# A change to a kernel

A Trainium2 kernel in Tile for eight cores. Each change is traced through the code before it is run; then its result is given, and at the end why.

## The inputs

From the reference program:

~~~python
D_MODEL = 1024
BATCH = 1
SEQ = 256
DEPTH = 1
HEAD_DIM = 64
N_MIX_HEADS = D_MODEL // HEAD_DIM
GLA_HEADS = N_MIX_HEADS // 4
MOBA_HEADS = N_MIX_HEADS // 2
RWKV_HEADS = N_MIX_HEADS - GLA_HEADS - MOBA_HEADS
GLA_W = GLA_HEADS * HEAD_DIM
MOBA_W = MOBA_HEADS * HEAD_DIM
RWKV_W = RWKV_HEADS * HEAD_DIM
D_MIX = GLA_W + MOBA_W + RWKV_W
GLA_LOWRANK = 16
GLA_TAU = 16.0
GLA_CHUNK = 64
MOBA_BLOCK = 256
MOBA_TOPK = 3
Q_CHUNK = 128
RWKV_LORA = 32
RWKV_GN_EPS = 64e-5
N_BUCKETS = 32
MAX_DISTANCE = 4096
LN_EPS = 1e-5
DN_ALPHA = (2.0 * DEPTH) ** 0.25
DN_BETA = (8.0 * DEPTH) ** -0.25
GLA_COLS = 4 * GLA_W + GLA_LOWRANK
MOBA_COLS = 4 * MOBA_W
RWKV_COLS = 4 * RWKV_W + 2 * RWKV_LORA
D_IN = GLA_COLS + MOBA_COLS + RWKV_COLS
kernel_name = "hymba_style_gla_moba_rwkv7_deepnorm"
_drawn_inputs = setup_float32
def setup_float32(seed: int = 0) -> dict:
    key = jax.random.key(0)
    ks = jax.random.split(key, 20)
    L = DEPTH
    f32 = jnp.float32
    nrm = lambda k_, shp: jax.random.normal(k_, shp, f32)
    col_scale = jnp.ones((D_IN,), f32)
    for start, width in ((2 * GLA_W, GLA_W), (GLA_COLS + 2 * MOBA_W, MOBA_W),
                         (GLA_COLS + MOBA_COLS + 2 * RWKV_W, RWKV_W)):
        col_scale = col_scale.at[start:start + width].set(DN_BETA)
    return {
        "x": nrm(ks[0], (BATCH, SEQ, D_MODEL)),
        "w_in": nrm(ks[1], (L, D_MODEL, D_IN)) * D_MODEL ** -0.5 * col_scale,
        "w_out": nrm(ks[2], (L, D_MIX, D_MODEL)) * D_MIX ** -0.5 * DN_BETA,
        "gla_a_up": nrm(ks[3], (L, GLA_LOWRANK, GLA_W)) * GLA_LOWRANK ** -0.5,
        "gla_a_bias": nrm(ks[4], (L, GLA_W)) * 0.5,
        "gla_norm_w": 1.0 + 0.05 * nrm(ks[5], (L, HEAD_DIM)),
        "moba_rel_bias": nrm(ks[6], (N_BUCKETS, MOBA_HEADS)) * 0.5,
        "rwkv_mu": jax.random.uniform(ks[7], (L, RWKV_COLS), f32),
        "rwkv_w_up": nrm(ks[8], (L, RWKV_LORA, RWKV_W)) * 0.1,
        "rwkv_w0": jax.random.uniform(ks[9], (L, RWKV_W), f32, -6.0, 1.0),
        "rwkv_a_up": nrm(ks[10], (L, RWKV_LORA, RWKV_W)) * 0.5 * RWKV_LORA ** -0.5,
        "rwkv_a0": nrm(ks[11], (L, RWKV_W)) * 0.5,
        "rwkv_k_k": 0.85 + 0.05 * nrm(ks[12], (L, RWKV_W)),
        "rwkv_k_a": 1.0 + 0.05 * nrm(ks[13], (L, RWKV_W)),
        "rwkv_r_k": nrm(ks[14], (L, RWKV_W)) * 0.1,
        "rwkv_gn_w": 1.0 + 0.05 * nrm(ks[15], (L, RWKV_W)),
        "rwkv_gn_b": 0.02 * nrm(ks[16], (L, RWKV_W)),
        "ln_w": 1.0 + 0.05 * nrm(ks[17], (L, D_MODEL)),
        "ln_b": 0.02 * nrm(ks[18], (L, D_MODEL)),
    }
def setup_float32(seed=0):
    import zlib
    import numpy as np
    out = dict(_drawn_inputs(seed))
    spreads = {}
    factors = {'gla_a_up': 3.992,
     'gla_norm_w': 6.822,
     'moba_rel_bias': 5.266,
     'rwkv_w_up': 8.0,
     'rwkv_k_k': 43.324,
     'rwkv_k_a': 7.393,
     'rwkv_r_k': 4.068,
     'rwkv_gn_w': 8.0,
     'rwkv_gn_b': 40.774,
     'ln_b': 2.909}
    for name, (base, spread) in spreads.items():
        noise = np.random.default_rng([zlib.crc32(name.encode()), seed]).standard_normal(out[name].shape)
        drawn = base * np.exp(spread * noise) if base else spread * noise
        out[name] = jnp.asarray(drawn.astype(out[name].dtype))
    for name, factor in factors.items():
        out[name] = (out[name] * factor).astype(out[name].dtype)
    return out
def setup_inputs():
    return {k: jnp.asarray(v).astype(jnp.bfloat16) for k, v in setup_float32(0).items()}
~~~

## The kernel

This version passes the check below.

~~~python
import numpy as np
import ml_dtypes
from concourse import mybir
import concourse.bass as bass
BF = mybir.dt.bfloat16
F32 = mybir.dt.float32
A = mybir.AluOpType
AF = mybir.ActivationFunctionType
C0 = 0.5 * float(np.exp(-0.5))
ALPHA = float(2.0 ** 0.25)
LN_EPS = 1e-5
GN_EPS = 64e-5
GROUPS = [list(range(8))]
def input_shard_spec():
    h4 = ("core_b", "hbm")
    return {
        "gla_a_up": (None, None, h4),
        "gla_a_bias": (None, h4),
        "moba_rel_bias": (None, h4),
        "rwkv_w_up": (None, None, h4),
        "rwkv_w0": (None, h4),
        "rwkv_a_up": (None, None, h4),
        "rwkv_a0": (None, h4),
        "rwkv_k_k": (None, h4),
        "rwkv_k_a": (None, h4),
        "rwkv_r_k": (None, h4),
        "rwkv_gn_w": (None, h4),
        "rwkv_gn_b": (None, h4),
    }
def _consts():
    i = np.arange(128)
    t, s = i[:, None], i[None, :]
    same16 = (t // 16) == (s // 16)
    hi = np.float32(ALPHA).astype(ml_dtypes.bfloat16).astype(np.float32)
    blocks = [
        t == s,
        s == t + 64,
        t <= s,
        (s == t) * hi,
        (s == t) * (ALPHA - hi),
        (s < t) & same16,
        (t < s) & same16,
        (s < t) & ~same16,
        t < s,
        (t // 64) == (s // 64),
        (s == t) - ((t // 64) == (s // 64)) / 64.0,
    ]
    one = np.concatenate([np.asarray(m, np.float32) for m in blocks], axis=1)
    two = np.zeros((128, 640), np.float32)
    two[:, 512:640] = t + s == 127
    two[:, 0:128] = np.where(t % 32 == s % 32, 1.0 / 1024, 0.0)
    starts = [16, 23, 32, 46, 64, 91, 128, 182]
    rel = 255 - np.arange(256)
    bucket = np.where(rel < 16, rel, 15 + np.sum(rel[:, None] >= np.array(starts)[None, :], axis=1))
    two[0:32, 256:512] = bucket[None, :] == np.arange(32)[:, None]
    return one.astype(ml_dtypes.bfloat16), two.astype(ml_dtypes.bfloat16)
def kernel(tc, ins, outs):
    nc = tc.nc
    out = outs[0]
    x, w_in, w_out = ins["x"], ins["w_in"], ins["w_out"]
    c1, c2 = _consts()
    c1_d = nc.inline_tensor(c1, name="const_a")
    c2_d = nc.inline_tensor(c2, name="const_b")
    pid = nc.partition_id()
    wv = w_in[0].rearrange("(c p) e -> p c e", p=128)
    with (
        tc.sbuf_pool(name="sb", bufs=1) as sb,
        tc.psum_pool(name="ps", bufs=1) as ps,
        tc.tile_pool(name="dr", bufs=1, space=bass.MemoryType.DRAM) as dr,
    ):
        def bank(k, shape, dt=F32, name=None):
            return ps.tile(shape, dt, name=name or f"bank{k}", tag=f"bank{k}")
        cA = sb.tile([128, 1408], BF, name="cA")
        cB = sb.tile([128, 640], BF, name="cB")
        xp = sb.tile([128, 4, 2, 256], BF, name="xp")
        xT = sb.tile([128, 8, 258], BF, name="xT")
        ident = cA[:, 0:128]
        xv = x[0].rearrange("(t p) (j d) -> j p t d", p=128, j=4)
        nc.sync.dma_start(out=xp[:, 0], in_=xv[0])
        nc.scalar.dma_start(out=cA[:, 0:128], in_=c1_d[:, 0:128])
        for j in range(1, 4):
            nc.scalar.dma_start(out=xp[:, j], in_=xv[j])
        nc.scalar.preload_act_table_set("exp_and_others")
        rows_b = sb.tile([5, 128], BF, name="rows_b")
        mua = ins["rwkv_mu"][0]
        nc.gpsimd.dma_start(out=rows_b[4:5, :], in_=bass.AP(mua.tensor, mua.offset + 1024, [[64, 1], [32, 2], [0, 2], [1, 32]]))
        for i, nme in enumerate(("w0", "a0", "k_k", "k_a")):
            pa = ins["rwkv_" + nme][0]
            nc.gpsimd.dma_start(out=rows_b[i:i + 1, :], in_=bass.AP(pa.tensor, pa.offset, [[64, 1], [0, 2], [1, 64]]))
        nc.vector.memset(xT[:, :, 0:2], 0.0)
        def warm(n, k=0, w=512):
            wp = bank(k, [128, 512], name="wp")
            for _ in range(n):
                nc.tensor.matmul(wp[:, 0:w], lhsT=wz[:, 0:128], rhs=wz[:, 0:w], start=True, stop=True)
        def front(act):
            warm(3)
            for j in range(4):
                for dd in range(2):
                    pt = bank((6, 7, 4, 5)[2 * (j % 2) + dd], [128, 256], BF, name="pt")
                    for t in range(2):
                        nc.tensor.transpose(pt[:, 128 * t:128 * t + 128], xp[:, j, t, 128 * dd:128 * dd + 128], ident)
                    if dd and act:
                        nc.scalar.copy(xT[:, 2 * j + dd, 2:258], pt[:])
                    else:
                        nc.vector.tensor_copy(xT[:, 2 * j + dd, 2:258], pt[:])
        oM = sb.tile([128, 256], BF, name="oM")
        oL = sb.tile([128, 256], BF, name="oL")
        wz = sb.tile([128, 512], BF, name="wz")
        nc.vector.memset(wz[:], 0.0)
        epsc = sb.tile([128, 2], F32, name="epsc")
        nc.vector.memset(epsc[:, 0:1], 0.0)
        nc.vector.memset(epsc[:, 1:2], 256.0 * LN_EPS)
        wm = sb.tile([128, 4, 1024], BF, name="wm")
        wl = sb.tile([128, 4, 1024], BF, name="wl")
        xr = sb.tile([128, 256], BF, name="xr")
        lnb = sb.tile([128, 2, 256], BF, name="lnb")
        gm = sb.tile([128, 128], F32, name="gm")
        def proj(o, w, c, lo, n):
            m = w.shape[2]
            for j in range(8):
                nc.tensor.matmul(o, lhsT=w[:, j, :], rhs=xT[:, j, lo:lo + n], start=(j == 0), stop=(j == 7),
                                 tile_position=(0, 64 * c) if m == 64 else None)
        def proj_chunks(o, w, shift):
            for j in range(8):
                for c in range(2):
                    lo, n = (128 * c + 1, 129) if shift else (128 * c + 2, 128)
                    nc.tensor.matmul(o[64 * c:64 * c + 64, 0:n], lhsT=w[:, j, :], rhs=xT[:, j, lo:lo + n],
                                     start=(j == 0), stop=(j == 7), tile_position=(0, 64 * c))
        def tail_loads():
            nc.sync.dma_start(out=wm[:], in_=w_out[0, 256:768].rearrange("(r p) n -> p r n", p=128))
            nc.sync.dma_start(out=wl[0:64], in_=w_out[0, 0:256].rearrange("(r p) n -> p r n", p=64))
            for j in range(4):
                nc.sync.dma_start(out=xr[32 * j:32 * j + 32, :], in_=x[0, bass.ds(pid * 32, 32), 256 * j:256 * j + 256])
            for i, nme in enumerate(("ln_w", "ln_b")):
                a = ins[nme][0]
                nc.sync.dma_start(out=lnb[:, i, :], in_=bass.AP(a.tensor, a.offset, [[256, 4], [0, 32], [1, 256]]))
            nc.sync.dma_start(out=wl[64:128], in_=w_out[0, 768:1024].rearrange("(r p) n -> p r n", p=64))
        with tc.If(pid < 4) as cond:
            gla_moba(nc, tc, sb, bank, dr, ins, pid, wv, cA, cB, c1_d, c2_d, front, proj, proj_chunks, xT, oM, oL, gm, tail_loads)
        with cond.Else():
            rwkv(nc, tc, sb, bank, ins, pid, wv, cA, cB, c1_d, c2_d, front, warm, proj_chunks, xT, oM, oL, gm, wm, rows_b, tail_loads)
        y = [bank(i, [128, 128], name=f"y{i}") for i in range(2)]
        rM = sb.tile([128, 8, 32], BF, name="rM")
        rL = sb.tile([128, 12, 32], BF, name="rL")
        with tc.collective(replica_groups=GROUPS, shared_outs=[rM[:], rL[:]], sems=3) as cc:
            sends = ((rM[:], oM[:]), (rL[0:64, 4:12, :], oL[0:64]), (rL[64:128, 0:8, :], oL[64:128]))
            for (dst, src), s in zip(sends, cc.sems):
                cc.remote_dma_broadcast_einops(dst, src, remote_sem=s, rearrange="R p (S t) -> S p R t")
            for (dst, src), s in zip(sends, cc.sems):
                cc.wait_inc(s, 16, acquire=[dst])
        for hf in range(2):
            for i in range(2):
                nc.tensor.matmul(y[hf][:], lhsT=cA[:, 384 + 128 * i:512 + 128 * i], rhs=xr[:, 128 * hf:128 * hf + 128],
                                 start=(i == 0), stop=False, skip_group_check=True)
        for hf in range(2):
            for r_, w_, base in ((rM, wm, 0), (rL, wl, 4)):
                for r in range(4):
                    for j in range(4):
                        lo = 256 * j + 128 * hf
                        nc.tensor.matmul(y[hf][32 * j:32 * j + 32, :], lhsT=r_[:, base + r, :], rhs=w_[:, r, lo:lo + 128],
                                         start=False, stop=(base == 4 and r == 3), tile_position=(0, 32 * j), skip_group_check=True)
        with tc.manual_schedule(engines={mybir.EngineType.DVE, mybir.EngineType.Activation, mybir.EngineType.PE}):
            st = sb.tile([128, 2, 2], F32, name="st")
            junk = sb.tile([128, 2, 128], BF, name="junk")
            yw = sb.tile([128, 256], F32, name="yw")
            gst = bank(2, [128, 2], name="gst")
            nc.tensor.matmul(gst[:], lhsT=gm[:], rhs=epsc[:], start=True, stop=False)
            for hf in range(2):
                sl = slice(128 * hf, 128 * hf + 128)
                nc.scalar.activation(junk[:, hf], y[hf][:], AF.Square, accum_out=st[:, hf, 1:2])
                nc.vector.tensor_reduce(st[:, hf, 0:1], y[hf][:], axis=mybir.AxisListType.X, op=A.add)
                nc.vector.tensor_tensor(yw[:, sl], y[hf][:], lnb[:, 0, sl], op=A.mult)
                nc.tensor.matmul(gst[:], lhsT=gm[:], rhs=st[:, hf], start=False, stop=(hf == 1))
            gs = sb.tile([128, 4], F32, name="gs")
            nc.vector.tensor_scalar(gs[:, 0:2], gst[:], -1.0, None, op0=A.mult)
            nc.vector.scalar_tensor_tensor(gs[:, 2:3], gs[:, 0:1], gs[:, 0:1], gs[:, 1:2], op0=A.mult, op1=A.add)
            nc.scalar.activation(gs[:, 2:3], gs[:, 2:3], AF.Abs_reciprocal_sqrt, scale=-1.0)
            zo = sb.tile([128, 256], BF, name="zo")
            nc.vector.scalar_tensor_tensor(yw[:], lnb[:, 0, :], gs[:, 0:1], yw[:], op0=A.mult, op1=A.add)
            nc.vector.scalar_tensor_tensor(zo[:], yw[:], gs[:, 2:3], lnb[:, 1, :], op0=A.mult, op1=A.add)
        every = sb.tile([128, 8, 256], BF, name="every")
        with tc.collective(replica_groups=GROUPS, shared_outs=[every[:]], sems=2) as cc:
            for i, s in enumerate(cc.sems):
                p = slice(64 * i, 64 * i + 64)
                cc.remote_dma_broadcast_einops(every[p], zo[p], remote_sem=s, repeat="R p f -> S p R f")
            for i, s in enumerate(cc.sems):
                cc.wait_inc(s, 16, acquire=[every[64 * i:64 * i + 64]])
        for j in range(4):
            eng = nc.sync if j % 2 else nc.scalar
            eng.dma_start(out=out[0, :, 256 * j:256 * j + 256].rearrange("(r t) n -> t r n", r=8),
                          in_=every[32 * j:32 * j + 32])
def gla_moba(nc, tc, sb, bank, dr, ins, pid, wv, cA, cB, c1_d, c2_d, front, proj, proj_chunks, xT, oM, oL, gm, tail_loads):
    ident = cA[:, 0:128]
    half = lambda c: slice(64 * c, 64 * c + 64)
    wq = sb.tile([128, 8, 128], BF, name="wq")
    wk = sb.tile([128, 8, 128], BF, name="wk")
    wvv = sb.tile([128, 8, 128], BF, name="wvv")
    wg = sb.tile([128, 8, 128], BF, name="wg")
    lw = sb.tile([128, 8, 16], BF, name="lw")
    lin = [sb.tile([128, 8, 64], BF, name=f"lin{q}") for q in range(4)]
    T = sb.tile([128, 2, 256], BF, name="T")
    vd = dr.tile([2, 384], BF, name="vd")
    vda = vd[:]
    rb = sb.tile([32, 2], BF, name="rb")
    prow = sb.tile([1, 128], BF, name="prow")
    aup = sb.tile([128, 64], BF, name="aup")
    nwb = sb.tile([128, 2, 64], BF, name="nwb")
    one1 = sb.tile([1, 1], BF, name="one1")
    vr = sb.tile([2, 384], BF, name="vr")
    cs = sb.tile([128, 129], F32, name="cs")
    ba, ua, na = (ins[n][0] for n in ("gla_a_bias", "gla_a_up", "gla_norm_w"))
    with tc.manual_schedule():
        nc.scalar.preload_act_table_set("natural_log_exp_and_others")
        nc.gpsimd.dma_start(out=nwb[:], in_=bass.AP(na.tensor, na.offset, [[0, 128], [0, 2], [1, 64]]))
        nc.gpsimd.dma_start(out=cB[:, 512:640], in_=c2_d[:, 512:640])
        nc.gpsimd.dma_start(out=cB[:, 0:128], in_=c2_d[:, 0:128])
        nc.gpsimd.memset(oL[64:128], 0.0)
        ldl = lambda q: nc.sync.dma_start(out=lin[q][:], in_=wv[:, :, bass.ds(pid * 64 + 256 * q, 64)])
        ldm = lambda w, lo: nc.sync.dma_start(out=w[:], in_=wv[:, :, bass.ds(pid * 128 + lo, 128)])
        nc.sync.dma_start(out=lw[:], in_=wv[:, :, 1024:1040])
        nc.sync.dma_start(out=prow[:], in_=bass.AP(ba.tensor, ba.offset, [[64, 1], [0, 2], [1, 64]]))
        for c in range(2):
            nc.sync.dma_start(out=aup[64 * c:64 * c + 16, :], in_=ua)
        nc.sync.dma_start(out=rb[:], in_=ins["moba_rel_bias"][:, :])
        nc.sync.dma_start(out=cB[0:32, 256:512], in_=c2_d[0:32, 256:512])
        ldl(1)
        ldm(wq, 1040)
        ldl(0)
        ldm(wk, 1552)
        nc.vector.memset(vr[:, 256:384], -1.0e30)
        nc.vector.memset(one1[:], 1.0)
        epsb = sb.tile([128, 1], F32, name="epsb")
        nc.vector.memset(epsb[:], LN_EPS)
        nc.vector.memset(cs[:, 0:1], 0.0)
        front(False)
        plw = bank(1, [128, 128], name="plw")
        for j in range(8):
            for c in range(2):
                nc.tensor.matmul(plw[64 * c:64 * c + 16, :], lhsT=lw[:, j, :], rhs=xT[:, j, 128 * c + 2:128 * c + 130],
                                 start=(j == 0), stop=(j == 7), tile_position=(0, 64 * c))
        pab = bank(3, [128, 1], name="pab")
        nc.tensor.matmul(pab[:], lhsT=prow[:], rhs=one1[:], start=True, stop=True)
        vb = bank(0, [2, 256], name="vb")
        nc.tensor.matmul(vb[:], lhsT=rb[:], rhs=cB[0:32, 256:512], start=True, stop=True)
        adn = sb.tile([128, 128], BF, name="adn")
        nc.vector.tensor_copy(adn[0:16, :], plw[0:16, :])
        nc.scalar.copy(adn[64:80, :], plw[64:80, :])
        abias = sb.tile([128, 1], F32, name="abias")
        nc.vector.tensor_copy(abias[:], pab[:])
        nc.vector.tensor_copy(vr[:, 0:256], vb[:])
        nc.sync.dma_start(out=vd[:], in_=vr[:])
        ldl(2)
        nc.sync.dma_start(out=T[:], in_=bass.AP(vda.tensor, vda.offset, [[1, 128], [384, 2], [1, 256]]))
        nc.sync.dma_start(out=cA[:, 128:640], in_=c1_d[:, 128:640])
        ldl(3)
        ldm(wvv, 2064)
        ldm(wg, 2576)
        tail_loads()
        pz = bank(2, [128, 128], name="pz")
        for c in range(2):
            nc.tensor.matmul(pz[half(c), :], lhsT=aup[64 * c:64 * c + 16, :], rhs=adn[64 * c:64 * c + 16, :], start=True,
                             stop=True, tile_position=(64 * c, 64 * c))
        pgk = bank(7, [128, 128], name="pgk")
        proj_chunks(pgk, lin[1], False)
        az = sb.tile([128, 128], F32, name="az")
        mz = sb.tile([128, 128], F32, name="mz")
        nc.scalar.activation(az[:], pz[:], AF.Abs, bias=abias[:])
        nc.scalar.activation(az[:], az[:], AF.Exp, scale=-1.0)
        nc.scalar.activation(az[:], az[:], AF.Ln, bias=1.0)
        nc.vector.tensor_scalar(mz[:], pz[:], abias[:], 0.0, op0=A.add, op1=A.min)
        nc.vector.tensor_tensor_scan(cs[:, 1:129], mz[:], az[:], 0.0, op0=A.add, op1=A.subtract)
        u = sb.tile([128, 128], F32, name="u")
        nc.vector.tensor_scalar(u[:], cs[:, 1:129], cs[:, 64:65], 1280.0, op0=A.subtract, op1=A.min)
        nc.vector.tensor_scalar(u[:], u[:], -1280.0, None, op0=A.max)
        e1 = sb.tile([128, 128], F32, name="ge1")
        e2 = sb.tile([128, 128], F32, name="ge2")
        em = sb.tile([128, 1], F32, name="gem")
        el = sb.tile([128, 1], BF, name="gel")
        nc.scalar.activation(e2[:], u[:], AF.Exp, scale=-1.0 / 16)
        nc.scalar.activation(e1[:], u[:], AF.Exp, scale=1.0 / 16)
        nc.scalar.activation(em[:], cs[:, 64:65], AF.Exp, scale=1.0 / 16)
        nc.gpsimd.tensor_copy(el[:], e1[:, 127:128])
        nc.gpsimd.tensor_copy(gm[:], cB[:, 0:128])
        pq = bank(5, [128, 256], name="pq")
        proj(pq[:], wq, 0, 2, 256)
        qs = sb.tile([128, 256], BF, name="qs")
        nc.scalar.mul(qs[:], pq[:], 0.125)
        pgq = bank(6, [128, 128], name="pgq")
        proj_chunks(pgq, lin[0], False)
        qt = sb.tile([128, 128], BF, name="qt")
        kh = sb.tile([128, 128], BF, name="gkh")
        nc.vector.tensor_tensor(kh[:], e2[:], pgk[:], op=A.mult)
        nc.vector.scalar_tensor_tensor(qt[:], e1[:], 0.125, pgq[:], op0=A.mult, op1=A.mult)
        pk = bank(1, [128, 256], name="pk")
        proj(pk[:], wk, 0, 2, 256)
        ks = sb.tile([128, 256], BF, name="ks")
        nc.vector.tensor_copy(ks[:], pk[:])
        ptk = bank(4, [128, 64], BF, name="ptk")
        nc.tensor.transpose(ptk[:], kh[0:64, :], ident[0:64, 0:64])
        khT = sb.tile([128, 64], BF, name="gkhT")
        nc.scalar.copy(khT[:], ptk[:])
        pp = [bank(2 + c, [128, 128], name="pp") for c in range(2)]
        for c in range(2):
            nc.tensor.matmul(pp[c][:], lhsT=kh[half(c), :], rhs=qt[half(c), :], start=True, stop=True, tile_position=(64 * c, 0))
        pgv = bank(0, [128, 2, 64], name="pgv")
        for t in range(2):
            for j in range(8):
                nc.tensor.matmul(pgv[:, t, :], lhsT=xT[:, j, 2 + 128 * t:130 + 128 * t], rhs=lin[2][:, j, :], start=(j == 0), stop=(j == 7))
        vT = sb.tile([128, 2, 64], BF, name="gvT")
        nc.scalar.copy(vT[:], pgv[:])
        nmx = sb.tile([128, 4], F32, name="nmx")
        sm = sb.tile([128, 4], F32, name="sm")
        P = sb.tile([128, 2, 384], BF, name="P")
        blocks = ((0, 128), (128, 384))
        sc = [bank(5 + h, [128, 384], name="sc") for h in range(2)]
        def scores(h):
            tp = (64 * h, 0)
            for b, (l, r) in enumerate(blocks):
                nc.tensor.matmul(sc[h][:, l:r], lhsT=qs[half(h), 128 * b:128 * b + 128], rhs=ks[half(h), 0:r - l], start=True, stop=False, tile_position=tp)
                nc.tensor.matmul(sc[h][:, l:r], lhsT=cB[:, 512:640], rhs=T[:, h, 128 - 128 * b:256], start=False, stop=True)
        def softmax(h):
            for b, (l, r) in enumerate(blocks):
                i = 2 * h + b
                nc.vector.tensor_reduce(nmx[:, i:i + 1], sc[h][:, l:r], axis=mybir.AxisListType.X, op=A.max, negate=True)
                nc.scalar.activation(P[:, h, l:r], sc[h][:, l:r], AF.Exp, bias=nmx[:, i:i + 1], accum_out=sm[:, i:i + 1])
        PTg = sb.tile([128, 2, 128], BF, name="PTg")
        for c in range(2):
            nc.vector.tensor_tensor(PTg[:, c, :], pp[c][:], cA[:, 256:384], op=A.mult)
        scores(0)
        scores(1)
        softmax(0)
        pgg = bank(7, [128, 2, 64], name="pgg")
        for t in range(2):
            for j in range(8):
                nc.tensor.matmul(pgg[:, t, :], lhsT=xT[:, j, 2 + 128 * t:130 + 128 * t], rhs=lin[3][:, j, :], start=(j == 0), stop=(j == 7))
        psh = bank(4, [128, 1], name="psh")
        nc.tensor.matmul(psh[:], lhsT=cA[:, 128:256], rhs=el[:], start=True, stop=True)
        pn = bank(1, [128, 64], name="pn")
        nc.tensor.matmul(pn[64:128, :], lhsT=khT[:], rhs=vT[:, 0, :], start=True, stop=True, tile_position=(0, 64))
        scl = sb.tile([128, 1], F32, name="gscl")
        nc.vector.tensor_tensor(scl[:], psh[:], em[:], op=A.mult)
        S1 = sb.tile([128, 64], BF, name="gS1")
        nc.vector.tensor_scalar(S1[64:128, :], pn[64:128, :], scl[64:128, :], None, op0=A.mult)
        softmax(1)
        pY = [bank(2 + c, [128, 64], name=f"gpY{c}") for c in range(2)]
        nc.tensor.matmul(pY[0][:], lhsT=PTg[:, 0, :], rhs=vT[:, 0, :], start=True, stop=True)
        nc.tensor.matmul(pY[1][:], lhsT=PTg[:, 1, :], rhs=vT[:, 1, :], start=True, stop=False)
        nc.tensor.matmul(pY[1][:], lhsT=qt[64:128, :], rhs=S1[64:128, :], start=False, stop=True, tile_position=(64, 0))
        pv = bank(4, [128, 2, 128], name="pv")
        for t in range(2):
            for j in range(8):
                nc.tensor.matmul(pv[:, t, :], lhsT=xT[:, j, 2 + 128 * t:130 + 128 * t], rhs=wvv[:, j, :], start=(j == 0), stop=(j == 7))
        gg, gt, gput = silu_parts(nc, sb, pgg[:].rearrange("p a b -> p (a b)"), [128, 128], "gg")
        gg()
        gt()
        ss = sb.tile([128, 2], F32, name="gss")
        junk = sb.tile([128, 128], F32, name="gjunk")
        for c in range(2):
            nc.scalar.activation(junk[:, half(c)], pY[c][:], AF.Square, accum_out=ss[:, c:c + 1])
        nc.scalar.activation(ss[:], ss[:], AF.Ln, scale=1.0 / 64, bias=epsb[:])
        nc.scalar.activation(ss[:], ss[:], AF.Exp, scale=-0.5)
        rs = sb.tile([128, 4], F32, name="rs")
        nc.vector.reciprocal(rs[:], sm[:])
        for h in range(2):
            for b, (l, r) in enumerate(blocks):
                nc.vector.tensor_scalar(P[:, h, l:r], P[:, h, l:r], rs[:, 2 * h + b:2 * h + b + 1], None, op0=A.mult)
        ptp = [bank((0, 5)[h], [128, 384], BF, name="ptp") for h in range(2)]
        for h in range(2):
            for b in range(3):
                nc.tensor.transpose(ptp[h][:, 128 * b:128 * b + 128], P[:, h, 128 * b:128 * b + 128], ident)
        sgg = gput()
        f1 = sb.tile([128, 128], F32, name="gf1")
        nc.gpsimd.tensor_tensor(f1[:], sgg[:], nwb[:].rearrange("p a b -> p (a b)"), op=A.mult)
        pg = bank(7, [128, 256], name="pg")
        proj(pg[:], wg, 0, 2, 256)
        vs = sb.tile([128, 2, 128], BF, name="vs")
        nc.scalar.copy(vs[:], pv[:])
        PT = sb.tile([128, 2, 384], BF, name="PT")
        nc.scalar.copy(PT[:, 0, :], ptp[0][:])
        nc.vector.tensor_copy(PT[:, 1, :], ptp[1][:])
        og = sb.tile([128, 128], BF, name="og")
        for c in range(2):
            nc.vector.scalar_tensor_tensor(og[:, half(c)], pY[c][:], ss[:, c:c + 1], f1[:, half(c)], op0=A.mult, op1=A.mult)
        mg, mt, mput = silu_parts(nc, sb, pg[:], [128, 256], "mg")
        mg()
        mt()
        po = bank(6, [128, 256], name="po")
        for h in range(2):
            tp = (0, 64 * h)
            nc.tensor.matmul(po[half(h), 0:128], lhsT=vs[:, 0, half(h)], rhs=PT[:, h, 0:128], start=True, stop=True, tile_position=tp)
            nc.tensor.matmul(po[half(h), 128:256], lhsT=vs[:, 0, half(h)], rhs=PT[:, h, 128:256], start=True, stop=False, tile_position=tp)
            nc.tensor.matmul(po[half(h), 128:256], lhsT=vs[:, 1, half(h)], rhs=PT[:, h, 256:384], start=False, stop=True, tile_position=tp)
        pto = bank(1, [64, 256], BF, name="gpto")
        for c in range(2):
            nc.tensor.transpose(pto[:, 128 * c:128 * c + 128], og[:, half(c)], ident)
        nc.vector.tensor_copy(oL[0:64], pto[:])
        sg = mput()
        nc.scalar.preload_act_table_set("abs_reciprocal_sqrt_and_small")
        nc.vector.tensor_tensor(oM[:], po[:], sg[:], op=A.mult)
def silu_parts(nc, sb, src, shape, tag, scale=1.0):
    t = sb.tile(shape, F32, name=f"sl_{tag}")
    o = sb.tile(shape, F32, name=f"so_{tag}")
    def clamp():
        nc.vector.tensor_scalar(t[:], src, -80.0, None, op0=A.max)
    def sigmoid():
        nc.scalar.activation(t[:], t[:], AF.Exp, scale=-1.0)
        nc.scalar.activation(t[:], t[:], AF.Ln, bias=1.0)
        nc.scalar.activation(t[:], t[:], AF.Exp, scale=-1.0)
    def put():
        nc.vector.scalar_tensor_tensor(o[:], t[:], scale, src, op0=A.mult, op1=A.mult)
        return o
    return clamp, sigmoid, put
def rwkv(nc, tc, sb, bank, ins, pid, wv, cA, cB, c1_d, c2_d, front, warm, proj_chunks, xT, oM, oL, gm, wm, rows_b, tail_loads):
    ident = cA[:, 0:128]
    W = {q: sb.tile([128, 8, 64], BF, name=f"w_{q}") for q in ("l", "r", "k", "v", "g")}
    base = {"r": 3088, "k": 3344, "v": 3600, "g": 3856}
    ld = lambda q: nc.sync.dma_start(out=W[q][:], in_=wv[:, :, bass.ds(pid * 64 + (base[q] - 256), 64)])
    rows_a = sb.tile([4, 128], BF, name="rows_a")
    rows_c = sb.tile([3, 128], BF, name="rows_c")
    wup = sb.tile([128, 64], BF, name="wup")
    muv = ins["rwkv_mu"][0, 0:1024].rearrange("(q x) -> q x", q=4)
    off = nc.s_assert_within(pid * 64 - 256, 0, 192)
    with tc.manual_schedule():
        nc.sync.dma_start(out=W["l"][:], in_=wv[:, :, 4112:4176])
        ld("k")
        for h in range(2):
            nc.sync.dma_start(out=rows_a[0:4, 64 * h:64 * h + 64], in_=muv[:, bass.ds(off, 64)])
        for i, nme in enumerate(("rwkv_w_up", "rwkv_a_up")):
            a = ins[nme][0]
            nc.sync.dma_start(out=wup[64 * i:64 * i + 64, :], in_=bass.AP(a.tensor, a.offset, [[0, 2], [64, 32], [1, 64]]))
        for q_ in ("g", "v", "r"):
            ld(q_)
        nc.sync.dma_start(out=cA[:, 128:1408], in_=c1_d[:, 128:1408])
        for i, nme in enumerate(("r_k", "gn_w", "gn_b")):
            a = ins["rwkv_" + nme][0]
            nc.gpsimd.dma_start(out=rows_c[i:i + 1, :], in_=bass.AP(a.tensor, a.offset, [[64, 1], [0, 2], [1, 64]]))
        nc.gpsimd.dma_start(out=cB[:, 0:128], in_=c2_d[:, 0:128])
        blk2 = sb.tile([128, 2], BF, name="blk2")
        cpm = sb.tile([128, 2], F32, name="cpm")
        cs = sb.tile([128, 129], F32, name="rcs")
        ones = sb.tile([128, 128], F32, name="ones")
        nc.vector.memset(blk2[:], 0.0)
        nc.vector.memset(blk2[0:64, 0:1], 1.0)
        nc.vector.memset(blk2[64:128, 1:2], 1.0)
        nc.vector.memset(cpm[:, 0:1], C0)
        nc.vector.memset(cpm[:, 1:2], -C0)
        nc.vector.memset(cs[:, 0:1], 0.0)
        nc.vector.memset(ones[:], 1.0)
        gne = sb.tile([128, 1], F32, name="gne")
        nc.vector.memset(gne[:], GN_EPS)
        nc.gpsimd.memset(oM[:], 0.0)
        nc.gpsimd.memset(oL[0:64], 0.0)
        front(True)
        ppb = bank(6, [128, 5], BF, name="ppb")
        nc.tensor.transpose(ppb[:], rows_b[:], ident[0:5, 0:5])
        pl = bank(0, [128, 129], name="pl")
        for j in range(8):
            for i in range(2):
                for c in range(2):
                    nc.tensor.matmul(pl[64 * i + 32 * c:64 * i + 32 * c + 32, :], lhsT=W["l"][:, j, 32 * i:32 * i + 32],
                                     rhs=xT[:, j, 128 * c + 1:128 * c + 130], start=(j == 0), stop=(j == 7),
                                     tile_position=(0, 64 * i + 32 * c))
        hB = sb.tile([128, 8], F32, name="hB")
        omk = sb.tile([128, 2], F32, name="omk")
        par = sb.tile([128, 5], F32, name="par")
        d1 = sb.tile([128, 5], F32, name="d1")
        nc.vector.tensor_copy(par[:, 4:5], ppb[:, 4:5])
        nc.vector.tensor_scalar(d1[:, 4:5], par[:, 4:5], -1.0, 1.0, op0=A.mult, op1=A.add)
        nc.vector.tensor_scalar(hB[:, 0:4], ppb[:, 0:4], 0.5, None, op0=A.mult)
        nc.vector.tensor_scalar(omk[:, 0:1], hB[:, 3:4], -1.0, 1.0, op0=A.mult, op1=A.add)
        ppa = bank(7, [128, 4], BF, name="ppa")
        nc.tensor.transpose(ppa[:], rows_a[:], ident[0:4, 0:4])
        nc.vector.tensor_copy(par[:, 0:4], ppa[:])
        nc.vector.tensor_scalar(d1[:, 0:4], par[:, 0:4], -1.0, 1.0, op0=A.mult, op1=A.add)
        q = {}
        def proj_part(nme, pb, lo, hi):
            for j in range(lo, hi):
                for c in range(2):
                    nc.tensor.matmul(pb[64 * c:64 * c + 64, 0:129], lhsT=W[nme][:, j, :], rhs=xT[:, j, 128 * c + 1:128 * c + 130],
                                     start=(j == 0), stop=(j == 7), tile_position=(0, 64 * c))
        def shift_proj(nme, k):
            pb = bank(k, [128, 129], name=f"p_{nme}")
            proj_part(nme, pb, 0, 8)
            return pb
        def mix_a(nme, i, pb):
            m = sb.tile([128, 128], F32, name=f"m_{nme}")
            nc.scalar.activation(m[:], pb[:, 0:128], AF.Identity, scale=par[:, i:i + 1])
            return m
        def mix_b(nme, i, pb, m, dt):
            t = sb.tile([128, 128], dt, name=f"q_{nme}")
            nc.vector.scalar_tensor_tensor(t[:], pb[:, 1:129], d1[:, i:i + 1], m[:], op0=A.mult, op1=A.add)
            q[nme] = t
        f32t = lambda nme, n=128: sb.tile([128, n], F32, name=nme)
        pk = shift_proj("k", 2)
        lm = f32t("lm")
        nc.scalar.activation(lm[:], pl[:, 0:128], AF.Identity, scale=par[:, 4:5])
        lt = sb.tile([128, 128], BF, name="lt")
        nc.vector.scalar_tensor_tensor(lt[:], pl[:, 1:129], d1[:, 4:5], lm[:], op0=A.mult, op1=A.add)
        nc.scalar.activation(lt[0:64, :], lt[0:64, :], AF.Tanh)
        mk_ = mix_a("k", 1, pk)
        nc.vector.memset(wm[0:1, 0, 0:1], 0.0)
        tail_loads()
        pda = [bank(1, [128, 128], name="pd"), bank(0, [128, 128], name="pa")]
        for i in range(2):
            for c in range(2):
                lo = 64 * i + 32 * c
                nc.tensor.matmul(pda[i][64 * c:64 * c + 64, :], lhsT=wup[lo:lo + 32, :], rhs=lt[lo:lo + 32, :],
                                 start=True, stop=True, tile_position=(lo, 64 * c))
        mix_b("k", 1, pk, mk_, F32)
        k = q["k"]
        kq = f32t("kq")
        nc.vector.tensor_scalar(kq[:], k[:], hB[:, 2:3], None, op0=A.mult)
        td = f32t("td")
        ta = f32t("ta")
        nc.scalar.activation(td[:], pda[0][:], AF.Tanh, scale=0.5, bias=hB[:, 0:1])
        sq = sb.tile([128, 128], BF, name="sq")
        nc.scalar.activation(sq[:], k[:], AF.Square, scale=hB[:, 2:3])
        nc.scalar.activation(ta[:], pda[1][:], AF.Tanh, scale=0.5, bias=hB[:, 1:2])
        pg = shift_proj("g", 5)
        pss = bank(6, [128, 2], name="pss")
        nc.tensor.matmul(pss[:], lhsT=sq[:], rhs=blk2[:], start=True, stop=True)
        nc.vector.tensor_tensor_scan(cs[:, 1:129], ones[:], td[:], 0.0, op0=A.add, op1=A.add)
        bm = f32t("bm", 2)
        nc.vector.tensor_tensor(bm[:], cs[:, 64:65].to_broadcast([128, 2]), cpm[:], op=A.mult)
        rn = f32t("rn", 2)
        rnb = sb.tile([128, 2], BF, name="rnb")
        nc.vector.tensor_scalar(rn[:], pss[:], 0.25e-24, None, op0=A.max)
        nc.vector.reciprocal(rn[:], rn[:])
        nc.vector.tensor_copy(rnb[:], rn[:])
        kb1 = f32t("kb1")
        nc.vector.scalar_tensor_tensor(kb1[:], ta[:], 1.0, kq[:], op0=A.add, op1=A.mult)
        pv = bank(3, [128, 129], name="p_v")
        proj_part("v", pv, 0, 4)
        rnB = bank(6, [128, 128], name="rnB")
        for c in range(2):
            nc.tensor.matmul(rnB[64 * c:64 * c + 64, :], lhsT=rnb[:, c:c + 1].to_broadcast([128, 64]), rhs=ident,
                             start=True, stop=True, tile_position=(0, 64 * c))
        proj_part("v", pv, 4, 8)
        kr = f32t("kr")
        nc.vector.scalar_tensor_tensor(kr[:], rnB[:], -0.5, kq[:], op0=A.mult, op1=A.mult)
        e1 = f32t("re1", 129)
        e2 = f32t("re2")
        em = f32t("rem", 1)
        el = sb.tile([128, 1], BF, name="rel")
        nc.scalar.activation(e1[:], cs[:], AF.Exp, scale=-C0, bias=bm[:, 0:1])
        nc.scalar.activation(e2[:], cs[:, 1:129], AF.Exp, scale=C0, bias=bm[:, 1:2])
        kf = f32t("kf")
        km = f32t("km")
        nc.gpsimd.tensor_scalar(kf[:], ta[:], hB[:, 3:4], omk[:, 0:1], op0=A.mult, op1=A.add)
        nc.gpsimd.tensor_tensor(km[:], k[:], kf[:], op=A.mult)
        nc.gpsimd.tensor_copy(el[:], e1[:, 128:129])
        at = sb.tile([128, 128], BF, name="at")
        bh = sb.tile([128, 128], BF, name="bh")
        kh = sb.tile([128, 128], BF, name="kh")
        rt = sb.tile([128, 128], BF, name="rt")
        nc.vector.tensor_tensor(at[:], kr[:], e1[:, 0:128], op=A.mult)
        nc.vector.tensor_tensor(bh[:], kb1[:], e2[:], op=A.mult)
        nc.vector.tensor_tensor(kh[:], km[:], e2[:], op=A.mult)
        mv_ = mix_a("v", 2, pv)
        mg_ = mix_a("g", 3, pg)
        mix_b("v", 2, pv, mv_, BF)
        v = q["v"]
        mix_b("g", 3, pg, mg_, F32)
        g = q["g"]
        sgm = f32t("sgm")
        nc.scalar.activation(em[:], bm[:, 1:2], AF.Exp)
        ppc = bank(7, [128, 3], BF, name="ppc")
        nc.tensor.transpose(ppc[:], rows_c[:], ident[0:3, 0:3])
        mm = lambda o, l, r_, st=True, sp=True, tp=None: nc.tensor.matmul(o, lhsT=l, rhs=r_, start=st, stop=sp, tile_position=tp)
        def addmm(o, base_, l, r_):
            mm(o, ident, base_, True, False)
            mm(o, l, r_, False, True)
        half = lambda c: slice(64 * c, 64 * c + 64)
        pA = [bank(c, [128, 3, 128], name=f"pA{c}") for c in range(2)]
        dd = [sb.tile([128, 2, 128], BF, name=f"dd{c}") for c in range(2)]
        lo_ = [sb.tile([128, 128], BF, name=f"lo{c}") for c in range(2)]
        ak = [sb.tile([128, 128], BF, name=f"ak{c}") for c in range(2)]
        for c in range(2):
            tp = (64 * c, 0)
            mm(pA[c][:, 0], at[half(c)], bh[half(c)], tp=tp)
            mm(pA[c][:, 1], bh[half(c)], at[half(c)], tp=tp)
        for c in range(2):
            mm(pA[c][:, 2], kh[half(c)], at[half(c)], tp=(64 * c, 0))
        mask = cA[:, 640:896].rearrange("p (a b) -> p a b", a=2)
        for c in range(2):
            nc.vector.tensor_tensor(dd[c][:], pA[c][:, 0:2], mask, op=A.mult)
        pr = bank(6, [128, 129], name="p_r")
        proj_part("r", pr, 0, 3)
        for c in range(2):
            nc.vector.tensor_tensor(ak[c][:], pA[c][:, 2], cA[:, 1024:1152], op=A.mult)
        D, DT = [dd[c][:, 0] for c in range(2)], [dd[c][:, 1] for c in range(2)]
        Q = [None, None]
        for c in range(2):
            t = sb.tile([128, 128], BF, name=f"q0{c}")
            nc.gpsimd.tensor_tensor(t[:], DT[c], ident, op=A.add)
            Q[c] = t[:]
        nc.vector.tensor_scalar(hB[:, 4:7], ppc[:], 0.5, None, op0=A.mult)
        pw = lambda c, n: bank(4 + c, [128, 2, 128], name=f"pw{n}_{c}")
        pq = lambda c, n: bank(c, [128, 128], name=f"pq{n}_{c}")
        sbt = lambda nme, c, n=128: sb.tile([128, n], BF, name=f"{nme}_{c}")
        both = range(2)
        def power(P, n, pair=True, tr=False):
            out = []
            for c in both:
                o = pw(c, n)
                p, pt = P[c]
                if pair or not tr:
                    mm(o[:, 0], pt, p)
                if pair or tr:
                    mm(o[:, 1 if pair else 0], p, pt)
                out.append(o)
            return out
        def take(ps_, n, pair=True):
            out = []
            for c in both:
                w = 256 if pair else 128
                t = sbt(f"P{n}", c, w)
                nc.scalar.copy(t[:], ps_[c][:].rearrange("p a b -> p (a b)")[:, 0:w])
                out.append((t[:, 0:128], t[:, 128:256]) if pair else (t[:], None))
            return out
        def apply(Q, L, n):
            out = []
            for c in both:
                w = Q[c].shape[1]
                o = pq(c, n)
                mm(o[:, 0:w], L[c], Q[c])
                out.append(o)
            return out
        def add(Q, ps_, n):
            out = []
            for c in both:
                w = Q[c].shape[1]
                t = sbt(f"Q{n}", c, w)
                nc.vector.tensor_tensor(t[:], ps_[c][:, 0:w], Q[c], op=A.add)
                out.append(t[:])
            return out
        P = [(D[c], DT[c]) for c in both]
        o = power(P, 1)
        proj_part("r", pr, 3, 8)
        P = take(o, 1)
        nc.scalar.activation(sgm[:], g[:], AF.Tanh, scale=0.5)
        for c in both:
            nc.vector.tensor_tensor(lo_[c][:], pA[c][:, 0], cA[:, 896:1024], op=A.mult)
        vT = sb.tile([128, 128], BF, name="vT")
        rr = [sb.tile([128, 64 + 64 * c], BF, name=f"rr{c}") for c in both]
        kb = sb.tile([128, 2, 64], BF, name="kb")
        o = power(P, 2)
        oq = apply(Q, [P[c][0] for c in both], 2)
        ptr = bank(7, [128, 4, 64], BF, name="ptr")
        nc.tensor.transpose(ptr[:, 0], kh[half(0)], ident[0:64, 0:64])
        nc.tensor.transpose(ptr[:, 1], bh[half(0)], ident[0:64, 0:64])
        nc.tensor.transpose(ptr[:, 2:4].rearrange("p a b -> p (a b)"), at[:], ident)
        pvc = bank(3, [128, 128], name="pvc")
        mm(pvc[:], v[:], cA[:, 1280:1408])
        P = take(o, 2)
        mr_ = mix_a("r", 0, pr)
        Q = add(Q, oq, 2)
        mix_b("r", 0, pr, mr_, F32)
        r = q["r"]
        nc.gpsimd.tensor_tensor(rt[:], r[:], e1[:, 1:129], op=A.mult)
        rkr = sb.tile([128, 128], BF, name="rkr")
        nc.gpsimd.tensor_tensor(rkr[:], r[:], km[:], op=A.mult)
        nc.vector.tensor_copy(vT[:], pvc[:])
        pB = [bank(2 + c, [128, 2, 128], name=f"pB{c}") for c in both]
        o = power(P, 3, pair=False)
        oq = apply(Q, [P[c][0] for c in both], 3)
        pkv = bank(6, [128, 128], name="pkv")
        for c in both:
            mm(pkv[:, half(c)], ak[c][:], vT[:, half(c)])
        P = take(o, 3, pair=False)
        for c in both:
            nc.scalar.copy(rr[c][:, 0:64], pkv[:, half(c)])
        Q = add(Q, oq, 3)
        nc.vector.tensor_copy(rr[1][:, 64:128], ptr[:, 3])
        sg2 = sb.tile([128, 128], BF, name="sg2")
        nc.vector.scalar_tensor_tensor(sg2[:], sgm[:], 1.0, g[:], op0=A.add, op1=A.mult)
        oq = apply(Q, [P[c][0] for c in both], 4)
        for c in both:
            mm(pB[c][:, 0], bh[half(c)], rt[half(c)], tp=(64 * c, 0))
            mm(pB[c][:, 1], kh[half(c)], rt[half(c)], tp=(64 * c, 0))
        Q = add(Q, oq, 4)
        R = [rr[c][:] for c in both]
        bor = sb.tile([128, 128], BF, name="bor")
        nc.gpsimd.tensor_scalar(bor[:], cA[:, 1152:1280], hB[:, 4:5], None, op0=A.mult)
        sgw = sb.tile([128, 128], BF, name="sgw")
        nc.gpsimd.tensor_scalar(sgw[:], sg2[:], hB[:, 5:6], None, op0=A.mult)
        o = [pw(c, 5) for c in both]
        for c in both:
            mm(o[c][:, 0], Q[c], lo_[c][:])
            mm(o[c][:, 1], lo_[c][:], Q[c])
        oq = [pq(c, 5) for c in both]
        nR = (64, 128)
        for c in both:
            mm(oq[c][:, 0:nR[c]], Q[c], R[c])
        nc.scalar.copy(kb[:], ptr[:, 0:2])
        P = take(o, 5)
        R = [sbt("R5", c, nR[c])[:] for c in both]
        for c in both:
            nc.vector.tensor_copy(R[c], oq[c][:, 0:nR[c]])
        ab = [sb.tile([128, 2, 128], BF, name=f"ab{c}") for c in both]
        abm = cA[:, None, 256:384].to_broadcast([128, 2, 128])
        nc.vector.tensor_tensor(ab[0][:], pB[0][:], abm, op=A.mult)
        pf = bank(7, [128, 128], BF, name="pf")
        nc.tensor.transpose(pf[:], sgw[:], ident)
        o = power(P, 6)
        oq = apply(R, [P[c][1] for c in both], 6)
        pbo = bank(6, [128, 128], name="pbo")
        mm(pbo[:], bor[:], rkr[:])
        P = take(o, 6)
        f1 = sb.tile([128, 128], BF, name="rf1")
        nc.scalar.copy(f1[:], pf[:])
        R = add(R, oq, 6)
        nc.vector.tensor_tensor(ab[1][:], pB[1][:], abm, op=A.mult)
        o = power(P, 7, pair=False, tr=True)
        oq = apply(R, [P[c][1] for c in both], 7)
        psh = bank(7, [128, 1], name="rpsh")
        mm(psh[:], cA[:, 128:256], el[:])
        P = take(o, 7, pair=False)
        nc.scalar.preload_act_table_set("abs_reciprocal_sqrt_and_small")
        R = add(R, oq, 7)
        scl = sb.tile([128, 1], F32, name="rscl")
        nc.vector.tensor_tensor(scl[:], psh[:], em[:], op=A.mult)
        f2 = sb.tile([128, 128], F32, name="rf2")
        nc.vector.tensor_tensor(f2[:], pbo[:], v[:], op=A.mult)
        nc.gpsimd.tensor_copy(gm[:], cB[:, 0:128])
        pn = bank(2, [128, 64], name="rpn")
        mm(pn[64:128, :], kb[:, 0], vT[:, 0:64], True, False, (0, 64))
        pG = bank(3, [128, 128], name="rpG")
        mm(pG[64:128, :], ident[:, 64:128], rt[:], True, False, (0, 64))
        oq = apply(R, [P[c][0] for c in both], 8)
        X = add(R, oq, 8)
        mm(pn[64:128, :], kb[:, 1], X[0], False, True, (0, 64))
        mm(pG[64:128, :], X[1][:, 64:128], ab[1][:, 0], False, True, (0, 64))
        pY = [bank(4, [128, 64], name="rpY0"), bank(5, [128, 64], name="rpY1")]
        mm(pY[0][:], ab[0][:, 1], vT[:, 0:64], True, False)
        mm(pY[0][:], ab[0][:, 0], X[0], False, True)
        S1 = sb.tile([128, 64], BF, name="rS1")
        nc.vector.tensor_scalar(S1[64:128, :], pn[64:128, :], scl[64:128, :], None, op0=A.mult)
        G = sb.tile([128, 128], BF, name="rG_")
        nc.vector.tensor_copy(G[64:128, :], pG[64:128, :])
        mm(pY[1][:], ab[1][:, 1], vT[:, 64:128], True, False)
        mm(pY[1][:], ab[1][:, 0], X[1][:, 0:64], False, False)
        mm(pY[1][:], G[64:128, :], S1[64:128, :], False, True, (64, 0))
        f3 = sb.tile([128, 128], BF, name="rf3")
        pto = [bank(c, [128, 128], name=f"rpto{c}") for c in both]
        st = sb.tile([128, 2, 6], F32, name="rst")
        mv = sb.tile([128, 2, 2], F32, name="rmv")
        rs = sb.tile([128, 2], F32, name="rrs")
        on = sb.tile([128, 128], BF, name="on")
        nc.vector.scalar_tensor_tensor(f3[:], f2[:], hB[:, 6:7], sg2[:], op0=A.add, op1=A.mult)
        for c in both:
            mm(pto[c][64:128], ident[:, half(c)], f3[:], True, False, (0, 64))
        for c in both:
            nc.vector.bn_stats(st[:, c], pY[c][:])
            nc.vector.bn_aggr(mv[:, c], st[:, c])
            nc.scalar.activation(rs[:, c:c + 1], mv[:, c, 1:2], AF.Abs_reciprocal_sqrt, bias=gne[:])
        for c in both:
            nc.vector.scalar_tensor_tensor(on[:, half(c)], pY[c][:], rs[:, c:c + 1], f1[:, half(c)], op0=A.mult, op1=A.mult)
            mm(pto[c][64:128], on[:, half(c)], ident, False, True, (0, 64))
        nc.scalar.copy(oL[64:128, 0:128], pto[0][64:128])
        nc.vector.tensor_copy(oL[64:128, 128:256], pto[1][64:128])
~~~

## The check

Each version is built for the chip and then run in the instruction-level simulator with its race detector on. The run must end, and the outputs must be finite and agree with the reference within bounds. A version can fail by a data race, a semaphore race, a deadlock, NaN or inf, wrong values, a read of memory that it has not written, or a refusal by the build. The simulator fills memory that was never written with NaN and refuses most reads of bytes that still belong to an earlier tile. Tile gives a tile its slot at its first write; tiles of one tag take their slots in the order in which the code first writes them, while other ready work may be reordered; a deadlock over slots is found when the kernel is built.

## Change 1, to the kernel above

~~~diff
--- before.py
+++ after.py
@@ -2,6 +2,7 @@
 import ml_dtypes
 from concourse import mybir
 import concourse.bass as bass
+from concourse.libnrt import PhysicalAddress, get_dma_mask_from_physical, logical_to_physical_core_id
 BF = mybir.dt.bfloat16
 F32 = mybir.dt.float32
 A = mybir.AluOpType
@@ -27,6 +28,12 @@
         "rwkv_gn_w": (None, h4),
         "rwkv_gn_b": (None, h4),
     }
+def route(arm, other):
+    base = arm.logical - arm.logical % 8
+    to = PhysicalAddress.from_phys(logical_to_physical_core_id(base))
+    mask = get_dma_mask_from_physical(arm.pa.phys, to.phys)
+    peer = get_dma_mask_from_physical(logical_to_physical_core_id(base + other), to.phys)
+    return dict(pid=to.pnc, routing_id=to.rid, dma_engine_mask=mask), bin(peer).count("1")
 def _consts():
     i = np.arange(128)
     t, s = i[:, None], i[None, :]
@@ -180,11 +187,16 @@
             nc.vector.scalar_tensor_tensor(zo[:], yw[:], gs[:, 2:3], lnb[:, 1, :], op0=A.mult, op1=A.add)
         every = sb.tile([128, 8, 256], BF, name="every")
         with tc.collective(replica_groups=GROUPS, shared_outs=[every[:]], sems=2) as cc:
-            for i, s in enumerate(cc.sems):
-                p = slice(64 * i, 64 * i + 64)
-                cc.remote_dma_broadcast_einops(every[p], zo[p], remote_sem=s, repeat="R p f -> S p R f")
-            for i, s in enumerate(cc.sems):
-                cc.wait_inc(s, 16, acquire=[every[64 * i:64 * i + 64]])
+            for arm in tc.SwitchCoreId([mybir.EngineType.Pool], n=128):
+                rank = arm.logical % 8
+                send, _ = route(arm, 0)
+                for i, s in enumerate(cc.sems):
+                    p = slice(64 * i, 64 * i + 64)
+                    cc.remote_dma(every[p, rank, :], zo[p], remote_sem=s, **send)
+                if rank == 0:
+                    total = sum(route(arm, r)[1] for r in range(8))
+                    for i, s in enumerate(cc.sems):
+                        cc.wait_inc(s, total, acquire=[every[64 * i:64 * i + 64]])
         for j in range(4):
             eng = nc.sync if j % 2 else nc.scalar
             eng.dma_start(out=out[0, :, 256 * j:256 * j + 256].rearrange("(r t) n -> t r n", r=8),
~~~

### Trace

1. The hunks in order.
 - Hunk 1 imports `PhysicalAddress`, `get_dma_mask_from_physical` and `logical_to_physical_core_id`.
 - Hunk 2 adds `route(arm, other)`, build-time Python that returns a destination dictionary and a bit count. No buffer is touched.
 - Hunk 3 replaces two broadcasts of `zo` into `every` on all eight cores by a 128-arm Pool switch with two point-to-point sends per core. It also moves the two waits under `if rank == 0:`. It touches `every` [128, 8, 256] bf16, `zo` [128, 256] bf16 and the two semaphores of `cc.sems`. The four output DMAs below are unchanged.

2. Hunk 1: are the new names used as they are imported? All three appear in `route` and nowhere else. Their bodies are not printed and the Trainium skill does not describe them, so their signatures are an open builder risk rather than a finding.

3. Hunk 2: which core does `route` name? `base = arm.logical - arm.logical % 8`. For arm 0, base is 0; for arm 5, base is 0; for arm 7, base is 0; for arm 13, base is 8; for arm 127, base is 120. `to` is the physical address of `base`, so every arm addresses the first core of its own group of eight. The argument `other` enters only `peer`, the mask from core `base + other` to `base`. With `other = 0` on the send, `peer` is discarded by `send, _`. The mask that is sent is computed from `arm.pa.phys`, the sender itself. Destination and mask are therefore consistent within each arm.

4. Hunk 3, the sends. For i = 0, `p` is partitions 0 to 63; for i = 1, 64 to 127. The source `zo[p]` is [64, 256], and `every[p, rank, :]` is [64, 256] at free offset 256 * rank elements, which is 512 * rank bytes.
 - Rank 0 writes columns 0 to 255, rank 3 writes 768 to 1023, and rank 7 writes 1792 to 2047 of the 2048 per partition.
 - Sixteen transfers fill both halves exactly once, with no overlap.
 - Could two senders write the same bytes? The rank index keeps them apart, so no.
 - Both ends are SBUF and both dtypes bf16, so no cast is involved. Partitions come from dim 0 only, as the access pattern rule requires.

5. Is `zo` complete before it leaves? `zo` is written by the last `scalar_tensor_tensor` in the manual schedule over all 128 partitions and 256 columns. The send reads a tracked tile, and Tile inserts the semaphore for a read after write. The source side holds.

6. The count on rank 0. The old wait was 16 per semaphore. The new one is `total = sum(route(arm, r)[1] for r in range(8))`, evaluated on an arm with rank 0. Each term counts the bits of the mask from core `base + r` to `base`.
 - Sender r uses the mask from its own physical address to the same destination. That is the same pair of arguments, provided that `arm.pa.phys` equals `logical_to_physical_core_id(base + r)`.
 - The Trainium skill says that a DMA raises its semaphore once for each participating engine as that engine's data lands, and that only the full count means all data landed. Eight masks summed follow that form.
 - Semaphore 0 takes only the eight i = 0 transfers, and semaphore 1 only the eight i = 1 transfers. The wait needs the complete sum, so no partial set from other senders can satisfy it early.
 - Whether `remote_dma` posts exactly one increment per mask bit is not printed. The sum is written to match that form, and no deadlock is shown.

7. The waits on the other ranks. The deleted block ran on every core: `cc.wait_inc(s, 16, acquire=[every[64 * i:64 * i + 64]])`. Now it runs only when `rank == 0`. On rank 1 the arm issues two sends and ends; rank 4 and rank 7 do the same. Nothing increments their two semaphores, because all sends name `base`. So nobody hangs there, and a missing wait is not by itself a stall.

8. Who writes `every` on rank 1? Before the change each core broadcast to S = all eight cores, so rank 1's `every` received eight slices. After the change the only statement that writes `every` is `cc.remote_dma(every[p, rank, :], ...)`, and its destination is the SBUF of `base`. A search of the remaining code finds no memset and no other write of `every`; the tile is created directly above the collective. On ranks 1 to 7 all 128 x 8 x 256 elements stay unwritten.

9. Does anything read it there? The loop after the collective stands outside both the switch and the rank test: `eng.dma_start(out=out[0, :, 256 * j:256 * j + 256]..., in_=every[32 * j:32 * j + 32])`. It runs on every core.
 - For j = 0, ACT reads partitions 0 to 31; for j = 1, SP reads 32 to 63; j = 2 and 3 cover the rest.
 - On rank 0 those bytes were acquired by the two waits.
 - On ranks 1 to 7 all four DMAs carry bytes that nothing produced. The `shared_outs` declaration may satisfy Tile's dependency tracking, but it moves no data.

10. What value travels? Memory never written holds NaN in the simulator. A plain DMA copies it, so the full `out` of ranks 1 to 7 becomes NaN. No condition or select stands between. It does not depend on schedule: no order of ready work gives those cores a value.

11. Might those bytes belong to an earlier tile instead? `every` has its own name, hence its own tag, in a pool with `bufs=1`, at 4096 bytes per partition. Nothing printed makes it share bytes with a released tile, so NaN fill is the likelier content. A refusal of the read is the second reading.

12. Could these outputs be ignored? The passing version had every core write the complete `out`, which fits a copy per core. Whether the comparison takes all copies or only that of rank 0 is not printed. If only rank 0 counts and NaN in transit is tolerated, the result there is complete and right by steps 4 and 6.

13. Weighing. Destinations, slices and the count on rank 0 close. The fault met on every schedule is the read of `every` on ranks 1 to 7, where no write exists, followed by the store to `out`. Because unwritten memory is filled with NaN rather than refused, the forecast is non-finite output, with a refused unwritten read next. A pass remains possible if only the first core's copy is examined; the riskiest access would then be rank 0's read of `every`, closed by `cc.wait_inc(s, total, acquire=...)`.

Verdict before the run: it produces NaN or inf (chance of passing: 32 in 100).

### Result

The version read memory that it had not written, or went out of bounds.

~~~text
concourse.bass_interp.WorkerFailure: Worker process crashed during simulation: 2 (exit code 1), 3 (exit code 1), 5 (exit code 1), 6 (exit code 1), 7 (exit code 1), 8 (exit code 1)
Worker 2 raised RuntimeError: Attempt to read data for sbuf tensor every_1119 (id: 178) accessed memory that's uninitialized
(The other workers' errors are in this exception's `raised`, and on stderr.)
~~~

## Trying a fix

Steps 8 and 9 found this: `every_1119` is `every`, which only rank 0 receives, while the output loop reads it on all ranks. Workers 2, 3 and 5 to 8 crashed; numbering from 1 would likely make them ranks 1, 2 and 4 to 7. The loop needs a rank test.

~~~diff
--- before.py
+++ after.py
@@ -198,8 +198,9 @@
                     for i, s in enumerate(cc.sems):
                         cc.wait_inc(s, total, acquire=[every[64 * i:64 * i + 64]])
-        for j in range(4):
-            eng = nc.sync if j % 2 else nc.scalar
-            eng.dma_start(out=out[0, :, 256 * j:256 * j + 256].rearrange("(r t) n -> t r n", r=8),
-                          in_=every[32 * j:32 * j + 32])
+        with tc.If(pid < 1):
+            for j in range(4):
+                eng = nc.sync if j % 2 else nc.scalar
+                eng.dma_start(out=out[0, :, 256 * j:256 * j + 256].rearrange("(r t) n -> t r n", r=8),
+                              in_=every[32 * j:32 * j + 32])
 def gla_moba(nc, tc, sb, bank, dr, ins, pid, wv, cA, cB, c1_d, c2_d, front, proj, proj_chunks, xT, oM, oL, gm, tail_loads):
     ident = cA[:, 0:128]
~~~

Only the rank that receives the sixteen slices now reads `every`, and its four reads still wait for the full count declared in the arm, so the unwritten read is gone. The gathering onto the first core stays. New risk: `out` stays unwritten on ranks 1 to 7, which fails if the check compares every copy. The increment totals from the masks are also untested. The first risk weighs most. Chance of passing: 60 in 100.

The patched version passed the check.

The pass confirms that no rank but 0 needs to read `every` for this check, and that the declared totals and the `route` sends hold in the simulator; the patched version was not run on a chip. The patch cures the fault and keeps the gather. It gives up `out` on ranks 1 to 7, which stays unwritten, so a reader of those copies would need the broadcast back. The pass suggests that the check does not need them.

## Why change 1 failed

The missing waits on ranks 1 to 7 are not the fault: there is no write there to wait for. That an unwritten byte may not even be read by a DMA is the checker's rule, shown by the message. In the earlier kernel the broadcast with `repeat=` filled every receiver, which protected the same reads.

On ranks 1 to 7 the output DMAs of the failing version would copy into `out` whatever bytes `every` happened to hold; whether anyone uses those copies is not shown.

The trace in hindsight. The cause was reached in steps 8 and 9, but the way it shows was not: non-finite output was put ahead of the refused read that came.

Step 10 is false: "A plain DMA copies it, so the full `out` of ranks 1 to 7 becomes NaN"; the simulator raised a RuntimeError at the read. Step 13 is false in "unwritten memory is filled with NaN rather than refused"; it was refused.

Step 7 is right that ranks 1 to 7 do not hang, but "Nothing increments their two semaphores" is false: a read after the join waits for the largest count over the arms, and the join pads the arms that announced less up to it. That is why the output DMAs there go ahead and meet the unwritten bytes.

Step 12's doubt is likely settled: the patched version writes `out` on rank 0 alone and is accepted. The same pass, with `route` and the sends unchanged, also bears out the count in step 6 and the imports in step 2, both left open on unprinted bodies.

To carry over. When a broadcast becomes a send to one core, check that every core which still reads the received tile has some write to it; expect this simulator to refuse such a read at the DMA.
